# A change to a kernel

A Trainium2 kernel in raw Bass. Each change is traced through the code before it is run; then its result is given, and at the end why.

## The inputs

From the reference program:

~~~python
D_MODEL = 1024
BATCH = 1
SEQ = 128
DEPTH = 2
DEC_BATCH = 1
DEC_SEQ = 256
PAST_LEN = 128
GRID_W = 64
Q_BLOCK = 128
ROPE_BASE = 10000.0
NORM_EPS = 1e-6
DIFF_HEADS = 4
DIFF_QK_DIM = 32
DIFF_V_DIM = 2 * DIFF_QK_DIM
MLA_HEADS = 4
MLA_Q_RANK = 256
MLA_KV_RANK = 128
MLA_NOPE_DIM = 64
MLA_ROPE_DIM = 32
MLA_V_DIM = 64
GQA_HEADS = 8
GQA_KV_HEADS = 2
GQA_HEAD_DIM = 64
GQA_GROUP = GQA_HEADS // GQA_KV_HEADS
MIX_WIDTH = DIFF_HEADS * DIFF_V_DIM + MLA_HEADS * MLA_V_DIM + GQA_HEADS * GQA_HEAD_DIM
IN_SIZES = (DIFF_HEADS * 2 * DIFF_QK_DIM, DIFF_HEADS * 2 * DIFF_QK_DIM, DIFF_HEADS * DIFF_V_DIM,
            MLA_Q_RANK, MLA_KV_RANK, MLA_ROPE_DIM,
            GQA_HEADS * GQA_HEAD_DIM, GQA_KV_HEADS * GQA_HEAD_DIM, GQA_KV_HEADS * GQA_HEAD_DIM)
PEER_HEADS = 8
PEER_N_KEYS = 128
PEER_N_EXPERTS = PEER_N_KEYS * PEER_N_KEYS
PEER_KEY_DIM = 256
PEER_TOPK = 16
PEER_BLOCK = 128
kernel_name = "hybrid_diffusion_peer_trunk_step"
~~~

The reference program's inputs, by name, type and shape:

~~~text
x_prompt: float32 [1, 128, 1024]
x_sample: float32 [1, 256, 1024]
c: float32 [1, 1024]
cache_diff_k: float32 [1, 2, 128, 4, 2, 32]
cache_diff_v: float32 [1, 2, 128, 4, 64]
cache_mla_ckv: float32 [1, 2, 128, 128]
cache_mla_krope: float32 [1, 2, 128, 32]
cache_gqa_k: float32 [1, 2, 128, 2, 64]
cache_gqa_v: float32 [1, 2, 128, 2, 64]
c_ctx: float32 [1024]
w_mod: float32 [2, 1024, 6144]
b_mod: float32 [2, 6144]
w_in: float32 [2, 1024, 1952]
diff_lambda: float32 [2, 4, 32]
diff_subln_g: float32 [2, 64]
mla_q_norm_g: float32 [2, 256]
mla_kv_norm_g: float32 [2, 128]
mla_w_uq: float32 [2, 256, 384]
mla_w_ukv: float32 [2, 128, 512]
gqa_q_norm_g: float32 [2, 64]
gqa_k_norm_g: float32 [2, 64]
w_out: float32 [2, 1024, 1024]
ln1_g: float32 [2, 1024]
ln1_b: float32 [2, 1024]
ln2_g: float32 [2, 1024]
ln2_b: float32 [2, 1024]
peer_wq: float32 [2, 1024, 2048]
peer_keys: float32 [2, 8, 2, 128, 128]
peer_u: float32 [2, 16384, 1024]
peer_v: float32 [2, 16384, 1024]
~~~

## The kernel

This version passes the check below. Parts that the changes do not touch are left out, as marked.

~~~python
import itertools
import math
from contextlib import ExitStack
import concourse.bass as bass
from concourse import mybir
F32 = mybir.dt.float32
I32 = mybir.dt.int32
U32 = mybir.dt.uint32
ALU = mybir.AluOpType
ACT = mybir.ActivationFunctionType
X = mybir.AxisListType.X
P = 128
D = 1024
KT = D // P
L = 2
# ... lines 16 to 18 left out
ALPHA = (2 * L) ** 0.25
# ... lines 20 to 22 left out
SLOTS = R_HEADS * TOPK
AQ, AK, AV, CQ, CKV, KR, GQ, GK, GV, WIN = 0, 256, 512, 768, 1024, 1152, 1184, 1696, 1824, 1952
# ... lines 25 to 28 left out
IN_C = WIN // IN_T
OUT_T = 4
WQ_T = 8
MOD_T = 4
UQ_N = 384
# ... lines 34 to 47 stand in the diff
AREA = KV + 4224
# ... lines 49 to 56 stand in the diff
    return c / len(win_pieces(x[1], x[2])) if x[0] == "win" else c
PREP_PIECES = {"P": 2, "S": 4}
HEAD_TURNS = 3
SOON = 3
WIN_ORDER = (3, 4, 5, 6, 7, 0, 1, 2)
def ln1_steps(l, s, b):
    return [("ln1", l, s, b, 0), ("h_t", l, s, b, 0)]
# ... lines 64 to 85 left out
def key_steps(l, s):
    out = [("k_t", l, s, b, 0) for b in BLOCKS[s]]
    if s == "S":
        out += [("cache_t", l, s, 0, 0)]
    return out + [("kv_mla", l, s, 0, 0)]
def block_steps(l, s, b):
    out = [("q_t", l, s, b, 0), ("q_rope", l, s, b, 0), ("qm_t", l, s, b, 0)]
# ... lines 93 to 99 stand in the diff
            out += [("topk", l, s, b, n - 2)]
        if n - 2 == R_HEADS // 2 - 1:
            out += [("pick", l, s, b, i) for i in (0, 1)]
        if n == WQ_T - 1:
            out += [("idx_t", l, s, b, 0)]
    return out + [("topk", l, s, b, R_HEADS - 1)] + [("pick", l, s, b, i) for i in (2, 3)] + [("idx_t", l, s, b, 1)]
def mod_steps(l, rows_=range(6)):
    return [("mod", l, "", row, c) for row in rows_ for c in range(MOD_T)]
def fill(steps, fillers, after):
    out, todo, due = [], list(fillers), 0
    for x in steps:
        out.append(x)
        due += after.get(x[0], 0)
        out += todo[:int(due)]
        todo, due = todo[int(due):], due % 1
    return out + todo
BEHIND = 4
LEAD = PART + 2 * BEHIND
BLEND = "u" * LEAD + ("vvvv" + "uuuu") * ((SLOTS - LEAD) // 4) + "v" * (SLOTS - (SLOTS - LEAD))
# ... lines 119 to 124 stand in the diff
    acts_due = []
    ahead = [0.0] + list(itertools.accumulate(PACE[kind] for kind in BLEND[4:]))
    def gathers_to(n):
        while sum(count.values()) < n:
            at = sum(count.values())
            kind = BLEND[at]
            k = count[kind]
            run = len(BLEND[at:n]) - len(BLEND[at:n].lstrip(kind))
            if kind == "v":
                run = -(-run // 4) * 4
            run = min(run, k // PART * PART + PART - k)
            if kind == "u" and acts_due:
                run = min(run, acts_due[0] - k)
            out.append((kind, l, "", b, (k, run)))
            count[kind] += run
            if acts_due and (count["u"] == acts_due[0] or kind == "v" and count["u"] == SLOTS):
                out.append(("act", l, "", b, acts_due.pop() // PART - 1))
            if kind == "u" and count[kind] % PART == 0:
                out.append(("gelu", l, "", b, count[kind] // PART - 1))
                acts_due.append(count[kind] + BEHIND)
    gathers_to(4)
    for x in side:
        out.append(x)
        done += 0 if x in beside else cost_of(x)
        gathers_to(4 + sum(w <= ahead[-1] * done / cost + 1e-6 for w in ahead[1:]))
# ... lines 150 to 156 stand in the diff
    p, s1, s2 = ln1_steps(0, "P", 0), ln1_steps(0, "S", 1), ln1_steps(0, "S", 2)
    win = win_steps(0, "P")
    first = mod_steps(0, (1, 0))
    steps = [("cond", 0, "", 0, 0)] + first[:2] + p[:1] + first[2:] + [("madd", 0, "", 0, 0), ("cols", 0, "", 0, 0)] + p[1:]
    steps += win[:1] + s1[:1] + win[1:2] + s2[:1] + win[2:]
    prompt = key_steps(0, "P") + block_steps(0, "P", 0)
    mix, norm = prompt.index(("mix", 0, "P", 0, 0)), prompt.index(("ln_h", 0, "P", 0, 0))
    cut = prompt.index(("pick", 0, "P", 0, 1)) + 1
    project = prompt.index(("wout", 0, "P", 0, OUT_T - 1)) + 1
# ... lines 166 to 172 stand in the diff
    search = fill(prompt[cut:], project, {"topk": 1, "pick": 2})
    steps += weave(0, 0, search + [x for x in sample if x[0] != "win"] + key_steps(0, "S") + block_steps(0, "S", 1), project)
    steps += weave(0, 1, fins(0, 0) + block_steps(0, "S", 2) + mod_steps(1, (4, 5)) + [("cols", 1, "", 0, 1)])
    steps += weave(0, 2, fins(0, 1) + ln1_steps(1, "P", 0) + win_steps(1, "P") + ln1_steps(1, "S", 1) + key_steps(1, "P") + block_steps(1, "P", 0))
    soon = [("win", 1, "S", n, 0) for n in WIN_ORDER[:SOON]]
# ... lines 178 to 184 stand in the diff
        l, b = divmod(i, 3)
        at = next(j for j, x in enumerate(steps) if x[0] == "h_t" and x[1] == l and x[3:] == (b, 2))
        if i > 0:
            was = divmod(i - 1, 3)
            at = max(at, next(j for j, x in enumerate(steps) if x[0] == "v" and (x[1], x[3]) == was and x[4][0] >= H_BACK))
# ... lines 190 to 219 stand in the diff
assert all(early_mod(x) for x in MODS[:EARLY])
def route_banks(e, mm):
    return (mm + 1, mm) if e == 1 else (mm, mm + (e < WQ_T))
def banks_used(x):
    kind, l, s, i, e = x
    if early_mod(x):
        return 0, 0
    if kind == "heads":
        return int(e < MATS), int(2 <= e < MATS + 2)
    if kind == "route":
        return (e < WQ_T) + (e > 0), 0
    return {"idx_t": (0, 1), "act": (0, 1), "cond": (0, 1), "mod": (1, 0), "cols": (1, 0), "row": (2, 0), "h_t": (0, 2), "k_t": (0, 2), "q_t": (1, 2), "qm_t": (0, 1),
            "cache_t": (0, 2), "kv_mla": (4 + KEYS.get(s, 0), 0), "win": (1, 0), "wout": (1, 0)}.get(kind, (0, 0))
def walk():
    mm = t = slot = 0
    for x in STEPS:
        yield x, mm, t, slot
        a, b = banks_used(x)
        mm, t = mm + a, t + b
        if x[0] in "uv":
            slot += x[4][1]
GATHERS = [(x[0], (3 * x[1] + x[3]) * SLOTS + x[4][0] + i) for x in STEPS if x[0] in "uv" for i in range(x[4][1])]
def column(i):
    return i // PART * PART + i % 4 * (PART // 4) + i % PART // 4
def spare_slot(what, first):
    kind, l, i = what
    if l > 0 or first > STEPS.index(("topk", 0, "P", 0, R_HEADS - 1)):
        return None
    if kind == "win" and i in WIN_ORDER[3:5]:
        return WRING + WIN_ORDER.index(i) - 3
# ... lines 250 to 252 left out
def load_plan():
    at = list(enumerate(STEPS))
    steps_at = {x: i for i, x in at}
    tiles = []
    for i, (kind, l, s, b, e) in at:
        if kind == "mod" and not early_mod((kind, l, s, b, e)):
            tiles.append([("mod", l, MOD_T * b + e), i, i])
# ... lines 260 to 266 left out
            tiles.append([("wout", l, e), i, i])
# ... lines 268 to 273 left out
    for n, tile in enumerate(tiles):
# ... lines 275 to 278 left out
        turns[slot] = turns.get(slot, 0) + 1
# ... lines 280 to 282 left out
        elif slot == WRING + 2:
            issue = STEPS.index(("wout", 0, "P", 0, 0)) + 1
        used[slot] = last
        tile += [slot, turns[slot], issue - 1]
        assert issue <= first, (what, issue, first)
        out.append((issue, first, "tile", n, what))
    for l in range(L):
        ends = [i for i, x in at if x[0] == "heads" and x[1] == l - 1 and x[3] == 2]
        out.append((max(ends) + 2 if ends else 0, max(ends) + 3 if ends else len(STEPS), "cache", l, ("cache", l)))
    return sorted(out, key=lambda x: (x[0], x[1])), tiles
def trunk_program(nc, t_in, t_out):
    with ExitStack() as ctx:
        def sb(name, shape, dt=F32):
            return ctx.enter_context(nc.sbuf_tensor(name, shape, dt))
        def ps(name, shape):
            return ctx.enter_context(nc.psum_tensor(name, shape, F32))
        def sem(name):
# ... lines 300 to 306 stand in the diff
        tok = sb("tok", [P, D])
        tmp = sb("tmp", [P, 1280])
        area = sb("area", [P, AREA])
        cache = sb("cache", [P, CA_N])
        ident = sb("ident", [P, P])
        iota = sb("iota", [P, TOPK])
        rope = sb("rope", [P, 2, 192])
        gain = sb("gain", [P, L, G_N])
        neglam = sb("neglam", [P, L])
        small = sb("small", [P, 64])
        newton = sb("newton", [P, 24])
        neg_max = sb("neg_max", [P, MATS])
        row_sum = sb("row_sum", [P, MATS])
        csp = sb("csp", [P, KT, 62])
        mods = sb("mods", [P, D])
        mod_t = sb("mod_t", [P, L, 2, KT, 4])
        sel = sb("sel", [P, 32])
        plus = sb("plus", [P, 8])
        i16 = sb("i16", [P, 16, TOPK], U32)
        bi = sb("bi", [P, R_HEADS, TOPK], U32)
        bit = sb("bit", [P, SLOTS], U32)
        eidx = sb("eidx", [P, 2, SLOTS], I32)
        gate = sb("gate", [P, 2, SLOTS])
        eidx_t = sb("eidx_t", [P, 2, P], I32)
        dots = sb("dots", [P, SLOTS])
        acts = sb("acts", [P, 2, TOKS, PART])
# ... lines 333 to 339 stand in the diff
        def cut(t, at, shape):
            n = int(math.prod(shape))
            v = t[:, at:at + n]
            if len(shape) == 2:
                v = v.rearrange("p (a b) -> p a b", b=shape[1])
# ... lines 345 to 352 left out
        def views(first, last, *shapes):
            out, at = [], first
            for shape in shapes:
                out.append(cut(area, at, shape))
                at += int(math.prod(shape))
            assert at <= last, (at, last)
# ... lines 359 to 367 left out
        dlam = cut(area, 0, (L, P))
        cond_rows = area[0:2 * KT, L * P:L * P + P]
        cond_e = area[0:2 * KT, L * P + P:L * P + 2 * P]
        t1, t2 = tmp[:, 0:640], tmp[:, 640:1280]
        tile_slots = [wt[:, i, :] for i in range(WRING)] + [area[:, KV + i * WIN:KV + (i + 1) * WIN] for i in range(2)]
        tile_slots += [area[:, 0:WT]]
        first_norm = {1: wide[:, WIN:WIN + D], 2: wide[:, WIN + D:WIN + 2 * D]}
        def mod_place(k):
            if k <= MOD_RING:
                return k, 1
            return (k - 1 - MOD_RING) % MOD_RING, (k - 1 - MOD_RING) // MOD_RING + 2
        def mod_slot(k):
            i = mod_place(k)[0]
            if i == MOD_RING:
                return wide[:, 2048:4096]
            return expert[:, 2 * i:2 * i + 2, :].rearrange("p a d -> p (a d)")
        const_in = sem("const_in")
# ... lines 385 to 391 stand in the diff
        mod_added = sem("mod_added")
        mod_landed = [sem(f"mod_landed{i}") for i in range(MOD_RING + 1)]
        first_ready = sem("first_ready")
        mods_summed = sem("mods_summed")
        xp_in = sem("xp_in")
        x_in = sem("x_in")
        mm_full = sem("mm_full")
        mm_free = sem("mm_free")
# ... lines 400 to 416 left out
        idx_ready = sem("idx_ready")
        landed = [sem(f"landed{i}") for i in range(RING)]
# ... lines 419 to 427 left out
        acc_read = sem("acc_read")
        y_ready = sem("y_ready")
        y_stored = sem("y_stored")
        v_seq = sem("v_seq")
# ... lines 432 to 442 left out
        def _(sp):
            for dst, src in ((ident[:], t_in["ident"]), (cond_rows, t_in["cond"])):
                sp.dma_start(dst, src).then_inc(cond_in, 16)
            sp.dma_start(x[:, 0, :], t_in["x_prompt"]).then_inc(xp_in, 16)
            sp.wait_ge(mods_zero, 1)
            for ll in range(L):
                for st in range(2):
                    sp.dma_start(mods[16 * ll + st:16 * ll + 12:2, :], t_in["b_mod"][ll]).then_inc(mods_in, 16)
# ... lines 451 to 453 left out
            for i, (_, _, ring, n, what) in enumerate(loads):
                if ring == "tile":
                    to, free_at = tile_uses[n][3], tile_uses[n][5]
                    if free_at >= 0:
                        sp.wait_ge(mm_free, mm_after[free_at])
                    src = t_in["w_" + what[0]][what[1], what[2]]
                    sp.dma_start(tile_slots[to][:, 0:src.shape[-1]], src).then_inc(w_in_slot[to], 16)
                if i == WRING - 1:
                    for dst, src in ((x[:, 1, :], t_in["x_sample"][0:P, :]), (x[:, 2, :], t_in["x_sample"][P:2 * P, :])):
                        sp.dma_start(dst, src).then_inc(x_in, 16)
                if i == WRING + 1:
                    for dst, src in ((gain[:], t_in["gain"].partition_broadcast(P)),
                                     (dlam, t_in["dlam"].partition_broadcast(P)), (rope[:], t_in["rope"]),
                                     (iota[:], t_in["iota"])):
                        sp.dma_start(dst, src).then_inc(const_in, 16)
                if ring == "cache":
                    if n > 0:
                        end = max(i for i, y in enumerate(STEPS) if y[0] == "wout" and y[1] == n - 1 and y[3] == 2 and y[4] == 0)
                        sp.wait_ge(mm_free, mm_after[end])
                    sp.dma_start(cache[:], t_in["cache"][n]).then_inc(cache_in, 16)
            ys = 0
            for b, dst in ((0, t_out["y_prompt"]), (1, t_out["y_sample"][0:P, :]), (2, t_out["y_sample"][P:2 * P, :])):
                ys += 1
                sp.wait_ge(y_ready, ys)
                sp.dma_start(dst, x[:, b, :]).then_inc(y_stored, 16)
            sp.wait_ge(y_stored, 16 * ys)
        @block.gpsimd
        def _(pool):
            table = t_in["experts"].rearrange("e (h d) -> (e h) d", h=2)
            pool.memset(mods[:], 0.0).then_inc(mods_zero, 1)
            for k, (_, l, _, row, c) in enumerate(MODS[:EARLY]):
                if k == MOD_RING + 1:
                    pool.wait_ge(mm_free, mm_after[tile_uses[WRING + 1][2]])
# ... lines 487 to 489 left out
                pool.dma_start(mod_slot(k), t_in["w_mod"][l, MOD_T * row + c]).then_inc(mod_landed[mod_place(k)[0]], 16)
# ... lines 491 to 497 left out
            for (kind, l, s, b, e), mm, t, slot in walk():
# ... lines 499 to 503 left out
                for k in range(k0, k0 + n):
                    g = slot + k - k0
                    if kind == "u" and k % HALF == 0:
                        halves += 1
                        pool.wait_ge(idx_ready, halves)
# ... lines 509 to 513 left out
                    if kind == "u":
                        at = eidx[:, part(l, b), k:k + 1]
                    else:
                        at = eidx_t[:, part(l, b), column(k):column(k) + 1]
                    pool.indirect_dma_start(expert[:, g % RING, :], None, table, bass.IndirectOffsetOnAxis(at, 0)
                                            ).then_inc(landed[g % RING], 16)
        @block.tensor
        def _(pe):
# ... lines 522 to 525 left out
            def mm_bank(u):
                if u >= 2:
                    pe.wait_ge(mm_free, u - 1)
                return mmb[u % 2]
# ... lines 530 to 539 left out
            for (kind, l, s, b, e), mm, t, slot in walk():
# ... lines 541 to 544 left out
                cols = slice(j * P, (j + 1) * P)
# ... lines 546 to 549 left out
                if kind == "mod":
# ... lines 551 to 554 left out
                    if early:
# ... lines 556 to 560 left out
                        begun.add(e // 2)
                    else:
                        bank = mm_bank(mm)
                        w, at_c, fresh = weights(), 0, True
                    at = 30 - 16 * l - 2 * b
                    for kt in range(KT):
                        q = 32 * (kt % 4)
                        m = pe.matmul((acc if early else bank)[q:q + 32, at_c:at_c + 256], csp[:, kt, at:at + 32],
                                      w[:, kt * 256:(kt + 1) * 256],
                                      start=fresh and kt < 4, stop=kt >= 4, skip_group_check=True)
                    m.then_inc(mod_full if early else mm_full, 1)
                if kind == "madd":
                    sums += 1
                    begun = set()
                if kind == "cols":
                    pe.wait_ge(mods_summed, sums)
                    if n("mods", 0) > EARLY:
                        pe.wait_ge(mod_added, n("mods", 0) - EARLY)
                    bank = mm_bank(mm)
                    at = 16 * l + 6 * e
                    for kt in range(KT):
                        m = pe.matmul(bank[:, 4 * kt:4 * kt + 4], mods[:, kt * P:(kt + 1) * P], sel[:, at:at + 4],
                                      start=True, stop=True)
                    m.then_inc(mm_full, 1)
                if kind == "row":
# ... lines 586 to 593 stand in the diff
                        pe.wait_ge(first_ready, b)
                        src = first_norm[b]
                    else:
                        pe.wait_ge(tok_ready, n("tok"))
                        src = tok[:]
                    for half in range(2):
                        bank = t_bank(t + half)
                        for q in range(4):
                            c = 4 * half + q
                            m = pe.transpose(bank[:, q * P:(q + 1) * P], src[:, c * P:(c + 1) * P], ident[:])
                        m.then_inc(t_full, 1)
                if kind == "win":
# ... lines 606 to 610 left out
                    bank, w = mm_bank(mm), w_win[b]
# ... lines 612 to 615 left out
                    m.then_inc(mm_full, 1)
                if kind == "wout":
                    if e == 0:
                        pe.wait_ge(t_free, t)
                    bank = mm_bank(mm)
# ... lines 621 to 624 left out
                    m.then_inc(mm_full, 1)
                if kind == "k_t":
                    pe.wait_ge(prep_done, n("prep"))
                    pe.wait_ge(mm_free, mm)
# ... lines 629 to 635 left out
                if kind == "q_t":
# ... lines 637 to 651 left out
                    m.then_inc(mm_full, 1)
                if kind == "qm_t":
                    if s == "S":
                        pe.wait_ge(roped, n("roped"))
                    else:
                        pe.wait_ge(mm_free, mm)
# ... lines 658 to 669 left out
                if kind == "kv_mla":
                    pe.wait_ge(t_free, t)
                    ukv = weights()[:, 0:UKV_N].rearrange("p (h c) -> p h c", h=4)
                    for h in range(4):
                        bank = mm_bank(mm + h)
                        pe.matmul(bank[0:64, 0:K], ukv[:, h, 0:64], ckvT[:, 0:K], start=True, stop=True
                                  ).then_inc(mm_full, 1)
                    for kb in range(KB):
                        bank = mm_bank(mm + 4 + kb)
                        pe.matmul(bank[:, 0:256], ckvT[:, kb * P:(kb + 1) * P], ukv[:, :, 64:128], start=True, stop=True
                                  ).then_inc(mm_full, 1)
                if kind == "heads":
                    if e == 0:
                        pe.wait_ge(mm_free, mm)
# ... lines 684 to 698 left out
                    def turns(m, u):
                        bank = t_bank(u)
                        pe.wait_ge(mm_free, at_mm[m] + 1)
# ... lines 702 to 731 left out
                if kind == "route":
# ... lines 733 to 736 left out
                    def queries():
# ... lines 738 to 743 left out
                        m.then_inc(mm_full, 1)
                        at_wq[e] = at_q, w
                    def scored():
                        use, w = at_wq[e - 1]
                        bank = mm_bank(at_s)
                        pe.wait_ge(mm_free, use + 1)
# ... lines 750 to 752 left out
                        m.then_inc(mm_full, 1)
# ... lines 754 to 759 left out
                if kind == "idx_t":
                    pe.wait_ge(idx_ready, 2 * (3 * l + b) + e + 1)
# ... lines 762 to 776 left out
                if kind == "v":
                    k0, cnt = e
                    for k in range(k0, k0 + cnt, 4):
                        g = slot + k - k0
                        q, c = k // PART, k % PART // 4
                        if k == 0 and 3 * l + b > 0:
                            pe.wait_ge(acc_read, 3 * l + b)
# ... lines 784 to 787 left out
                        at = 32 * c
                        for half, i in itertools.product(range(2), range(4)):
                            cs = slice(half * 512, half * 512 + 512)
                            if half == 0:
                                pe.wait_ge(landed[(g + i) % RING], 16 * ((g + i) // RING + 1))
# ... lines 793 to 798 left out
        def _(act):
            n = counter()
            def link(ins):
                ins.then_inc(a_seq, 1)
                act.wait_ge(a_seq, n("a_seq"))
            def mm_copy(dst, src_of, u):
                act.wait_ge(mm_full, n("mm_full"))
                act.activation(dst, src_of(mmb[u % 2]), ACT.Copy).then_inc(mm_free, 1)
            def weigh(src, buf):
# ... lines 808 to 812 left out
                act.sem_inc(strip_ready, 1)
# ... lines 814 to 819 left out
            for (kind, l, s, b, e), mm, t, slot in walk():
                B = BLOCKS.get(s, ())
                NB, KB = len(B), KEYS.get(s, 0)
                K = KB * P
                j = max(b - 1, 0)
                cols = slice(j * P, (j + 1) * P)
# ... lines 826 to 830 left out
                if (kind, l, s) == ("k_t", 0, "P"):
                    act.wait_ge(lam_dots, 2 * L)
                    act.activation(small[:, 8:8 + 2 * L], small[:, 0:2 * L], ACT.Exp).then_inc(lam_exp, 1)
                if kind == "mod" and not early_mod((kind, l, s, b, e)):
                    n("mm_full")
                    act.wait_ge(mod_added, n("mods"))
# ... lines 837 to 848 stand in the diff
                if kind == "h_t" and e != 1:
                    act.wait_ge(mm_free, at_cols[l, e // 2] + 1)
                    c = mod_t[:, l, e // 2]
                    st = int(b > 0)
                    for half in range(2):
                        bank = t_wait(t + half)
                        for q in range(4):
                            kt = 4 * half + q
# ... lines 857 to 859 left out
                if kind == "h_t" and e == 1:
                    for half in range(2):
                        bank = t_wait(t + half)
                        act.activation(hT[:, 4 * half:4 * half + 4, b * P:(b + 1) * P],
                                       bank[:].rearrange("p (a c) -> p a c", a=4), ACT.Copy).then_inc(t_free, 1)
                if kind == "win":
# ... lines 866 to 868 left out
                    dst = wide[:, j0 * WIN:j1 * WIN].rearrange("p (j c) -> p j c", j=j1 - j0)
                    mm_copy(dst[:, :, b * IN_C:(b + 1) * IN_C],
                            lambda bk: bk[:, j0 * 256:j1 * 256].rearrange("p (j c) -> p j c", j=j1 - j0)[:, :, 0:IN_C], mm)
                if kind == "prep" and e == PREP_PIECES[s] - 1:
                    n("prep_out")
                if kind == "k_t":
# ... lines 875 to 877 left out
                    act.activation(ckvT[:, cols], bank[:, 384:512], ACT.Copy).then_inc(t_free, 1)
# ... lines 879 to 882 left out
                if kind == "q_t":
                    routed = n("routed", 2) - 2
                    if routed > 0:
                        act.wait_ge(idx_ready, routed)
# ... lines 887 to 912 left out
                if kind == "heads":
# ... lines 914 to 920 left out
                    if 0 <= m < MATS:
                        act.wait_ge(nmax_ready, n("nmax"))
                        act.activation(E[:, m % 2, 0:K], mmb[at_mm[m] % 2][:, 0:K], ACT.Exp, bias=neg_max[:, m:m + 1],
                                       accum_out=row_sum[:, m:m + 1]).then_inc(mm_free, 1)
                    if 2 <= e < MATS + 2:
                        turned(e - 2, t)
                if kind == "wout" and e == 0 and s == "P":
                    act.wait_ge(prep_done, n("prep_out", 0))
                    act.wait_ge(mm_free, mm)
# ... lines 930 to 949 left out
                if kind == "pick" and e % 2 == 1:
                    act.wait_ge(gate_diff, n("gate"))
                    half = gate[:, part(l, b), e // 2 * SLOTS // 2:(e // 2 + 1) * SLOTS // 2]
                    act.activation(half, half, ACT.Exp).then_inc(gate_exp, 1)
# ... lines 954 to 965 left out
                if kind == "act":
# ... lines 967 to 973 left out
                    act.sem_inc(t_free, 1)
            act.wait_ge(kv_stored, n("kv_out", 0))
        @block.vector
        def _(v):
            n = counter()
            def link(ins):
                ins.then_inc(v_seq, 1)
                v.wait_ge(v_seq, n("v_seq"))
            def inv_sqrt(dst, src, scale):
                w = src.shape[-1]
                link(v.tensor_scalar(newton[:, 0:w], src, scale, EPS, ALU.mult, ALU.add))
                newton_steps(dst)
            def newton_steps(dst):
                w = dst.shape[-1]
                val, t = newton[:, 0:w], newton[:, 12:12 + w]
                link(v.tensor_scalar(t.bitcast(U32), val.bitcast(U32), 1, None, ALU.logical_shift_right))
                link(v.tensor_scalar(dst.bitcast(U32), t.bitcast(U32), -1.0, float(0x5F3759DF), ALU.mult, ALU.add))
                for _ in range(3):
                    link(v.tensor_tensor(t, dst, dst, ALU.mult))
                    link(v.scalar_tensor_tensor(out=t, in0=t, scalar=-0.5, in1=val, op0=ALU.mult, op1=ALU.mult))
                    link(v.scalar_tensor_tensor(out=dst, in0=t, scalar=1.5, in1=dst, op0=ALU.add, op1=ALU.mult))
            def moments(src):
                for c in range(2):
                    link(v.bn_stats(small[:, 16 + 6 * c:22 + 6 * c], src[:, c * 512:(c + 1) * 512]))
                link(v.bn_aggr(small[:, 28:30], small[:, 16:28]))
                val, t, y = newton[:, 0:1], newton[:, 12:13], small[:, 30:31]
                link(v.tensor_scalar(val, small[:, 29:30], EPS, -2.0 ** 26, ALU.add, ALU.mult))
                link(v.tensor_scalar(t.bitcast(U32), val.bitcast(U32), 1, None, ALU.logical_shift_right))
                link(v.tensor_scalar(y.bitcast(U32), t.bitcast(U32), -1.0, float(0x5F3759DF + (1 << 30)), ALU.mult, ALU.add))
                for three in (3.0, 12.0, 768.0):
                    link(v.scalar_tensor_tensor(out=t, in0=y, scalar=y, in1=val, op0=ALU.mult, op1=ALU.mult))
                    link(v.scalar_tensor_tensor(out=y, in0=t, scalar=three, in1=y, op0=ALU.add, op1=ALU.mult))
# ... lines 1006 to 1016 stand in the diff
            def rms(p, c0, c1, g0, l, scale):
                link(v.scalar_tensor_tensor(out=p[:, c0:c1], in0=p[:, c0:c1], scalar=scale,
                                            in1=gain[:, l, g0:g0 + c1 - c0], op0=ALU.mult, op1=ALU.mult))
            def head_squares(p, heads):
                w = heads * 64
                link(v.tensor_tensor(t1[:, 0:w], p, p, ALU.mult))
                link(v.tensor_reduce(small[:, 34:34 + heads], t1[:, 0:w].rearrange("p (h d) -> p h d", d=64), X, ALU.add))
            def head_rms(p, heads, gains):
                p3 = p.rearrange("p (h d) -> p h d", d=64)
                link(v.tensor_tensor(p3, p3, small[:, 34:34 + heads].unsqueeze(2).to_broadcast([P, heads, 64]), ALU.mult))
                for h0, h1, g in gains:
                    link(v.tensor_tensor(p3[:, h0:h1], p3[:, h0:h1], g.unsqueeze(1).to_broadcast([P, h1 - h0, 64]),
                                         ALU.mult))
            def rotate(p3, groups, half, table):
                w = 2 * half
                cos, sin = table[:, 0:w], table[:, w:2 * w]
                a = t1[:, 0:groups * w].rearrange("p (g w) -> p g w", w=w)
                c = t2[:, 0:groups * w].rearrange("p (g w) -> p g w", w=w)
                link(v.tensor_tensor(a, p3, cos.unsqueeze(1).to_broadcast([P, groups, w]), ALU.mult))
                link(v.tensor_tensor(c[:, :, 0:half], p3[:, :, half:w],
                                     sin[:, 0:half].unsqueeze(1).to_broadcast([P, groups, half]), ALU.mult))
                link(v.tensor_tensor(c[:, :, half:w], p3[:, :, 0:half],
# ... lines 1039 to 1047 stand in the diff
            v.wait_ge(cond_in, 32)
            id4 = ident[:].rearrange("p (g c) -> p g c", g=4)
            link(v.tensor_tensor(sel[:], id4[:, 0], id4[:, 1], ALU.add))
            link(v.tensor_tensor(sel[:], sel[:], id4[:, 2], ALU.add))
            link(v.tensor_tensor(sel[:], sel[:], id4[:, 3], ALU.add))
            scales = ident[:, 0:32].rearrange("p (l c) -> p l c", l=2)
            link(v.tensor_tensor(plus[:, 0:4].rearrange("p (l c) -> p l c", l=2), scales[:, :, 2:4], scales[:, :, 8:10],
                                 ALU.add))
            link(v.tensor_reduce(plus[:, 4:5], plus[:, 0:4], X, ALU.add))
            v.wait_ge(cond_exp, 1)
            link(v.tensor_scalar(cond_e, cond_e, 1.0, None, ALU.add))
            link(v.reciprocal(cond_e, cond_e))
            v.tensor_tensor(cond_rows, cond_rows, cond_e, ALU.mult).then_inc(cond_silu, 1)
            v.wait_ge(mods_in, 16 * 3 * L)
            link(v.tensor_scalar(mods[:], mods[:], plus[:, 4:5], None, ALU.add))
            def lambdas():
                v.wait_ge(const_in, 16 * N_CONST)
                for l in range(L):
                    for i in range(2):
                        v.tensor_tensor_reduce(t1[:, 64 * l + 32 * i:64 * l + 32 * i + 32],
                                               dlam[:, l, 64 * i:64 * i + 32], dlam[:, l, 64 * i + 32:64 * i + 64], 1.0,
                                               0.0, ALU.mult, ALU.add, small[:, 2 * l + i:2 * l + i + 1]
# ... lines 1070 to 1072 left out
            def lambda_ends():
                v.wait_ge(lam_exp, 1)
                for l in range(L):
                    link(v.tensor_scalar(neglam[:, l:l + 1], small[:, 9 + 2 * l:10 + 2 * l],
                                         small[:, 8 + 2 * l:9 + 2 * l], -lambda_init(l), ALU.subtract, ALU.add))
            full = 0
            for (kind, l, s, b, e), mm, t, slot in walk():
                B = BLOCKS.get(s, ())
                NB, KB = len(B), KEYS.get(s, 0)
                K = KB * P
                p = proj(b) if kind == "prep" else None
                full += banks_used((kind, l, s, b, e))[0] if kind != "heads" else 0
                if kind == "mod" and not early_mod((kind, l, s, b, e)):
                    k = n("late") - 1
                    cs_ = slice(e * 256, e * 256 + 256)
                    v.wait_ge(mm_full, full)
                    if k > 0:
                        v.wait_ge(mod_added, k)
                    v.tensor_tensor(mods[:, cs_], mods[:, cs_], mmb[mm % 2][:, 0:256], ALU.add).then_inc(mod_added, 1)
                if kind == "mod" and early_mod((kind, l, s, b, e)):
                    n("early")
                if kind == "madd":
                    v.wait_ge(mod_full, n("early", 0))
                    if full > 0:
                        v.wait_ge(mm_full, full)
# ... lines 1098 to 1104 stand in the diff
                    lambda_ends()
                if kind == "ln1":
                    if l == 0:
                        v.wait_ge(x_in if b > 0 else xp_in, 32 if b > 0 else 16)
                    if l == 0 and b > 0:
                        normed(first_norm[b], x[:, b, :])
                        v.sem_inc(first_ready, 1)
                    else:
                        v.wait_ge(t_free, t)
                        normed(tok[:], x[:, b, :])
                        v.sem_inc(tok_ready, 1)
# ... lines 1116 to 1118 left out
                if kind == "prep":
                    if e != 2:
                        v.wait_ge(mm_free, at_win[{0: 4, 1: 7, 3: 2}[e]] + 1)
                    at = 58 + 2 * max(b - 1, 0)
                    two = small[:, at:at + 2]
# ... lines 1124 to 1126 left out
                    if e == 1:
                        head_squares(p[:, GQ:GV], 10)
                        link(v.tensor_scalar(newton[:, 0:1], two[:, 0:1], 1.0 / (CKV - CQ), EPS, ALU.mult, ALU.add))
                        link(v.tensor_scalar(newton[:, 1:2], two[:, 1:2], 1.0 / (KR - CKV), EPS, ALU.mult, ALU.add))
# ... lines 1131 to 1141 left out
                    if e == PREP_PIECES[s] - 1:
                        v.sem_inc(prep_done, 1)
                if kind == "q_rope" and s == "S":
                    v.wait_ge(mm_free, mm)
                    rotate(qm.rearrange("p (h d) -> p h d", d=96)[:, :, 64:96], 4, 16, rope[:, b - 1, 0:64])
                    v.sem_inc(roped, 1)
                if kind == "heads":
# ... lines 1149 to 1156 left out
                    for m0 in {11: (0,), 19: (8,), 22: (16,)}.get(e, ()):
# ... lines 1158 to 1160 left out
                        link(v.reciprocal(small[:, 46:46 + cnt], row_sum[:, m0:m0 + cnt]))
                        dst = od if m0 == 0 else tok[:, 64 * (m0 - 4):64 * (m0 - 4 + cnt)]
                        v.tensor_tensor(dst.rearrange("p (h d) -> p h d", d=64),
                                        ob[:, 0:64 * cnt].rearrange("p (h d) -> p h d", d=64),
                                        small[:, 46:46 + cnt].unsqueeze(2).to_broadcast([P, cnt, 64]),
# ... lines 1166 to 1168 left out
                    if e == 13:
                        pair = od.rearrange("p (h c d) -> p h c d", c=2, d=64)
                        link(v.scalar_tensor_tensor(out=diff.rearrange("p (h d) -> p h d", d=64), in0=pair[:, :, 1],
                                                    scalar=neglam[:, l:l + 1], in1=pair[:, :, 0],
                                                    op0=ALU.mult, op1=ALU.add))
                        head_squares(diff, 4)
                    if e == 15:
                        inv_sqrt(small[:, 34:38], small[:, 34:38], 1.0 / 64)
                    if e == 17:
                        head_rms(diff, 4, ((0, 4, gain[:, l, G_SUB:G_KV]),))
                if kind == "mix":
                    v.sem_inc(tok_ready, 1)
                    n("tok")
# ... lines 1182 to 1197 stand in the diff
                    n("tok")
                if kind == "route" and e > 0:
                    if e == 1:
                        at_scores = {}
                    at_scores[e - 1] = route_banks(e, mm)[1]
                if kind == "topk":
                    v.wait_ge(mm_free, at_scores[e] + 1)
# ... lines 1205 to 1212 left out
                    v.sem_inc(topk_done, 1)
# ... lines 1214 to 1219 left out
                    link(v.tensor_tensor(cand, v16[:, 2 * e, :].unsqueeze(2).to_broadcast([P, 16, 16]),
                                         v16[:, 2 * e + 1, :].unsqueeze(1).to_broadcast([P, 16, 16]), ALU.add))
# ... lines 1222 to 1226 left out
                if kind == "pick":
# ... lines 1228 to 1246 left out
                    if i == 1:
# ... lines 1248 to 1260 left out
                        v.wait_ge(gate_exp, n("gate"))
# ... lines 1262 to 1266 left out
                        v.sem_inc(idx_ready, 1)
                if kind == "u":
# ... lines 1269 to 1271 left out
                    for k in range(k0, k0 + cnt):
                        g = slot + k - k0
                        r = g % RING
                        v.wait_ge(landed[r], 16 * (g // RING + 1))
                        v.tensor_tensor_reduce(expert[:, r, :], expert[:, r, :], hb[:], 1.0, 0.0,
                                               ALU.mult, ALU.add, dots[:, k:k + 1]).then_inc(dot_ready, 1)
# ... lines 1278 to 1281 left out
                if kind == "gelu":
                    v.wait_ge(dot_ready, SLOTS * (3 * l + b) + PART * (e + 1))
                    link(v.tensor_tensor(poly, xs, xs, ALU.mult))
                    link(v.tensor_scalar(poly, poly, 0.044715 * GELU_C, GELU_C, ALU.mult, ALU.add))
                    v.tensor_tensor(poly, poly, xs, ALU.mult).then_inc(tanh_in, 1)
                if kind == "act":
# ... lines 1288 to 1291 left out
                    link(v.scalar_tensor_tensor(out=th, in0=th, scalar=1.0, in1=xs, op0=ALU.add, op1=ALU.mult))
                    v.tensor_tensor(acts[:, e % 2], th.unsqueeze(1).to_broadcast([P, TOKS, PART]),
                                    gate[:, part(l, b), sl].unsqueeze(1).to_broadcast([P, TOKS, PART]), ALU.mult
                                    ).then_inc(act_ready, 1)
                if kind == "idx_t" and e == 1:
                    at_idx_t = t
# ... lines 1298 to 1315 stand in the diff
_OUTS = (("y_prompt", (P, D)), ("y_sample", (2 * P, D)), ("diff_k", (L, P, 256)), ("diff_v", (L, P, 256)),
         ("mla_ckv", (L, P, 128)), ("mla_krope", (L, P, 32)), ("gqa_k", (L, P, 128)), ("gqa_v", (L, P, 128)))
def _tiled(w, width):
    import numpy as np
    layers, rows, cols = w.shape
    v = w.reshape(layers, rows // P, P, cols // width, width)
    return np.ascontiguousarray(v.transpose(0, 3, 2, 1, 4)).reshape(layers, cols // width, P, rows // P * width)
# ... lines 1323 to 1381 left out
~~~

## The check

Each version is built for the chip and then run in the instruction-level simulator with its race detector on. The run must end, and the outputs must be finite and agree with the reference within bounds. A version can fail by a data race, a semaphore race, a deadlock, NaN or inf, wrong values, a read of memory that it has not written, or a refusal by the build. The simulator fills memory that was never written with NaN and refuses most reads of bytes that still belong to an earlier tile.

## Change 1, to the kernel above

~~~diff
--- before.py
+++ after.py
@@ -34,14 +34,13 @@
 UKV_N = 512
 MATS = 20
 SCALE = [32 ** -0.5] * 8 + [96 ** -0.5] * 4 + [64 ** -0.5] * 8
-RING = 15
+RING = 17
 WRING = 3
 HALF = SLOTS // 2
 PART = SLOTS // 4
 TOKS = P // PART
 STRIP = PART * PART // TOKS
 GELU_C = (2 / math.pi) ** 0.5
-RROWS = 2
 BLOCKS = {"P": (0,), "S": (1, 2)}
 KEYS = {"P": 1, "S": 3}
 KV = 3840
@@ -49,8 +48,8 @@
 def lambda_init(l):
     return 0.8 - 0.6 * math.exp(-0.3 * l)
 COST = {"mod": 2.8, "madd": 1.3, "cols": 1.5, "ln1": 5.5, "h_t": 2.5, "win": 6.8, "prep": (1.2, 7, 2.6, 3), "k_t": 2, "q_t": 4, "q_rope": 1.5,
-        "qm_t": 1, "cache_t": 2, "kv_mla": 5, "heads": 2, "mix": 1, "wout": 3.6, "ln_x": (2.5, 5.2, 2.5),
-        "ln_h": 5.2, "route": 1.5, "topk": 4.7, "pick": (4.4, 6.5, 4.4, 6.5), "fin": (1.3, 6.5, 2.5), "idx_t": 1}
+        "qm_t": 1, "cache_t": 2, "kv_mla": 5, "heads": 2, "mix": 1, "wout": 3.6, "ln_x": (2.5, 5.2, 1.3, 1.3), "row": 0.5,
+        "ln_h": 5.2, "route": 1.5, "topk": 4.7, "pick": (4.4, 6.5, 4.4, 6.5), "fin": (1.3, 6.5, 1.3, 1.3), "idx_t": 1}
 def cost_of(x):
     c = COST[x[0]]
     c = c[x[4]] if type(c) is tuple else c
@@ -93,7 +92,7 @@
     out += [("heads", l, s, b, i) for i in range(MATS + HEAD_TURNS)]
     out += [("mix", l, s, b, 0), ("h_t", l, s, b, 1)]
     out += [("wout", l, s, b, n) for n in range(OUT_T)]
-    out += [("ln_x", l, s, b, i) for i in range(3)] + [("ln_h", l, s, b, 0), ("h_t", l, s, b, 2)]
+    out += [("ln_x", l, s, b, i) for i in range(4)] + [("ln_h", l, s, b, 0), ("h_t", l, s, b, 2)]
     for n in range(WQ_T + 1):
         out += [("route", l, s, b, n)]
         if n >= 2:
@@ -119,6 +118,7 @@
 H_BACK = 96
 PACE = {"u": 0.5, "v": 1.0}
 def weave(l, b, side, beside=()):
+    side = with_rows(side) + [("row", l, "", b, gate_row(l, b))]
     out = []
     cost, done = sum(cost_of(x) for x in side if x not in beside), 0
     count = {"u": 0, "v": 0}
@@ -150,7 +150,7 @@
     gathers_to(2 * SLOTS)
     return out
 def fins(l, b):
-    return [("fin", l, "", b, i) for i in range(3)]
+    return [("fin", l, "", b, i) for i in range(4)]
 def early_mod(x):
     return x[0] == "mod" and (x[1] == 0 or x[3] < 4)
 def plan():
@@ -166,7 +166,8 @@
     rest = mod_steps(0, (5,)) + mod_steps(1, range(4))
     steps += fill(prompt[:mix], mod_steps(0, (2,)) + [("madd", 0, "", 0, 1)] + mod_steps(0, (3, 4)) + rest[:2],
                   {"k_t": 1, "kv_mla": 1, "q_t": 1, "qm_t": 2, "heads": 0.45})
-    steps += prompt[mix:project] + [("madd", 0, "", 0, 2), ("cols", 0, "", 0, 1)] + fill(prompt[project:norm], s1[1:] + s2[1:] + rest[2:4], {"ln_x": 2})
+    steps += prompt[mix:project] + [("madd", 0, "", 0, 2), ("cols", 0, "", 0, 1)]
+    steps += with_rows(fill(prompt[project:norm], s1[1:] + s2[1:] + rest[2:4], {"ln_x": 1.5}))
     steps += fill(prompt[norm:cut], rest[4:] + [("madd", 0, "", 0, 3), ("cols", 1, "", 0, 0)], {"route": 1, "topk": 0.5, "pick": 4})
     sample = win_steps(0, "S")
     project = [x for x in sample if x[0] == "win"]
@@ -178,7 +179,7 @@
     steps += weave(1, 0, fins(0, 2)[:1] + soon + fins(0, 2)[1:] + ln1_steps(1, "S", 2) + win_steps(1, "S") + key_steps(1, "S")
                    + block_steps(1, "S", 1), soon)
     steps += weave(1, 1, fins(1, 0) + block_steps(1, "S", 2))
-    steps += weave(1, 2, fins(1, 1)) + fins(1, 2)
+    steps += weave(1, 2, fins(1, 1)) + with_rows(fins(1, 2))
     return with_h(steps)
 def with_h(steps):
     for i in range(3 * L):
@@ -190,30 +191,19 @@
         assert at < steps.index(("u", l, "", b, (0, 4)))
         steps = steps[:at + 1] + [("h_b", l, "", b, 0)] + steps[at + 1:]
     return steps
+def gate_row(l, b):
+    return 16 * l + 10 + int(b > 0)
 def rows_wanted(x):
     kind, l, s, b, e = x
     st = {"P": 0, "S": 1}.get(s, int(b > 0))
     return tuple(16 * l + (2 * r + st if r < 6 else 6 + r) for r in
-                 {("ln_x", 0): (2,), ("ln_x", 2): (6, 7), ("fin", 0): (5,), ("fin", 2): (8, 9)}.get((kind, e), ()))
+                 {("ln_x", 0): (2,), ("ln_x", 2): (6,), ("ln_x", 3): (7,), ("fin", 2): (8,), ("fin", 3): (9,)}.get((kind, e), ()))
 def with_rows(steps):
-    def after(i, x):
-        kind, l, s, b, e = x
-        if kind == "fin":
-            return i - 2 if e == 0 else steps.index((kind, l, s, b, 0))
-        return steps.index({0: ("wout", l, s, b, OUT_T - 2), 2: ("ln_x", l, s, b, 0)}[e])
-    put, released = {}, []
-    for i, x in enumerate(steps):
-        for j in rows_wanted(x):
-            mods = [m for m, y in enumerate(steps) if y[0] == "mod" and y[1] == j // 16 and y[3] == j % 16 // 2]
-            if mods and early_mod(steps[mods[-1]]):
-                mods = [next(m for m, y in enumerate(steps) if y[0] == "madd" and m > mods[-1])]
-            at = max([after(i, x)] + mods[-1:]) + 1
-            assert at <= i and (len(released) < RROWS or released[-RROWS] < at), (x, j)
-            released.append(i)
-            put.setdefault(at, []).append(("row", x[1], "", 0, j))
-    return [y for i, x in enumerate(steps) for y in put.get(i, []) + [x]]
-STEPS = with_rows(plan())
+    return [y for x in steps for y in [("row", x[1], "", 0, j) for j in rows_wanted(x)] + [x]]
+STEPS = plan()
 MODS = [x for x in STEPS if x[0] == "mod"]
+for at, step in enumerate(STEPS):
+    assert step[0] != "row" or all(STEPS.index(y) < at for y in MODS if y[1] == step[4] // 16 and y[3] == step[4] % 16 // 2)
 EARLY = sum(early_mod(x) for x in MODS)
 SUMS = sum(x[0] == "madd" for x in STEPS)
 MOD_RING = RING // 2
@@ -300,7 +290,6 @@
             return ctx.enter_context(nc.semaphore(name))
         expert = sb("expert", [P, RING, D])
         wt = sb("wt", [P, WRING, WT])
-        rows = sb("rows", [P, RROWS, D])
         x = sb("x", [P, 3, D])
         hT = sb("hT", [P, KT, 3 * P])
         wide = sb("wide", [P, 4096])
@@ -333,7 +322,8 @@
         gelu = sb("gelu", [P, 2, PART])
         strip = sb("strip", [P, 2, 4, STRIP])
         acc = ps("acc", [P, D])
-        mmb = [ps(f"mmb{i}", [P, 512]) for i in range(2)]
+        mm2 = ps("mmb", [P, D])
+        mmb = [mm2[:, 512 * i:512 * (i + 1)] for i in range(2)]
         hb = ps("hb", [P, D])
         trb = ps("trb", [P, 512])
         ob = ps("ob", [P, 512])
@@ -385,7 +375,6 @@
         cache_in = sem("cache_in")
         w_in_slot = [sem(f"w_in_slot{i}") for i in range(WRING + 3)]
         cond_in = sem("cond_in")
-        rows_used = sem("rows_used")
         mods_zero = sem("mods_zero")
         mods_in = sem("mods_in")
         mod_full = sem("mod_full")
@@ -586,8 +575,9 @@
                     pe.wait_ge(mods_summed, sums)
                     if n("mods", 0) > EARLY:
                         pe.wait_ge(mod_added, n("mods", 0) - EARLY)
-                    for half in range(2):
-                        pe.matmul(mm_bank(mm + half)[:], sel[:, e:e + 1].to_broadcast([P, P]),
+                    for u in (mm, mm + 1):
+                        half = u % 2
+                        pe.matmul(mm_bank(u), sel[:, e:e + 1].to_broadcast([P, P]),
                                   mods[:, half * 512:half * 512 + 512], start=True, stop=True).then_inc(mm_full, 1)
                 if kind == "h_t":
                     if l == 0 and b > 0 and e == 0:
@@ -837,12 +827,15 @@
                     if mm > 0:
                         act.wait_ge(mm_free, mm)
                     act.sem_inc(mm_free, 1)
-                if kind == "row":
-                    k = n("rows") - 1
-                    if k >= RROWS:
-                        act.wait_ge(rows_used, k - RROWS + 1)
-                    for half in range(2):
-                        mm_copy(rows[:, k % RROWS, half * 512:half * 512 + 512], lambda bk: bk[:], mm + half)
+                if kind == "row" and e != gate_row(l, b):
+                    n("mm_full", 2)
+                if kind == "row" and e == gate_row(l, b):
+                    act.wait_ge(idx_ready, n("gate", 0))
+                    if l == L - 1 and b > 0:
+                        act.wait_ge(y_ready, b)
+                    for u in (mm, mm + 1):
+                        half = u % 2
+                        mm_copy(tmp[:, half * 512:half * 512 + 512], lambda bk: bk[:], u)
                 if kind == "cols":
                     mm_copy(mod_t[:, l, e], lambda bk: bk[:, 0:4 * KT].rearrange("p (a c) -> p a c", c=4), mm)
                     at_cols[l, e] = mm
@@ -1006,11 +999,12 @@
             def normed(dst, src):
                 moments(src)
                 link(v.tensor_scalar(dst, src, small[:, 28:29], small[:, 30:31], ALU.subtract, ALU.mult))
-            def affine(dst, z, gain_row, bias_row):
-                link(v.scalar_tensor_tensor(out=z, in0=z, scalar=small[:, 28:29], in1=gain_row(), op0=ALU.subtract,
-                                            op1=ALU.mult))
-                link(v.scalar_tensor_tensor(out=dst, in0=z, scalar=small[:, 30:31], in1=bias_row(), op0=ALU.mult,
-                                            op1=ALU.add))
+            def affine_gain(z):
+                link(v.scalar_tensor_tensor(out=z, in0=z, scalar=small[:, 28:29], in1=row(), op0=ALU.subtract, op1=ALU.mult))
+                row_used()
+            def affine_bias(dst, z):
+                link(v.scalar_tensor_tensor(out=dst, in0=z, scalar=small[:, 30:31], in1=row(), op0=ALU.mult, op1=ALU.add))
+                row_used()
             def squares(p, c0, c1, dst):
                 link(v.tensor_tensor_reduce(t1[:, 0:c1 - c0], p[:, c0:c1], p[:, c0:c1], 1.0, 0.0,
                                             ALU.mult, ALU.add, dst))
@@ -1039,9 +1033,10 @@
                                      sin[:, half:w].unsqueeze(1).to_broadcast([P, groups, half]), ALU.mult))
                 link(v.tensor_tensor(p3, a, c, ALU.add))
             def row():
-                k = n("row") - 1
-                v.wait_ge(mm_free, at_row[k] + 2)
-                return rows[:, k % RROWS, :]
+                v.wait_ge(mm_full, at_row[n("row") - 1])
+                return mm2[:]
+            def row_used():
+                v.sem_inc(mm_free, 2)
             at_idx_t = at_act_t = None
             at_win = {}
             at_row = []
@@ -1098,7 +1093,10 @@
                     v.tensor_tensor(mods[:], mods[:], acc[:], ALU.add).then_inc(mods_summed, 1)
                     v.wait_ge(mods_summed, n("sums"))
                 if kind == "row":
-                    at_row.append(mm)
+                    at_row.append(full)
+                    if e == gate_row(l, b):
+                        at_row.pop()
+                        at_gate = mm
                 if (kind, l, b, e) == ("prep", 0, 0, 0):
                     lambdas()
                 if (kind, l, s, e) == ("heads", 0, "P", 4):
@@ -1182,16 +1180,17 @@
                 if kind == "ln_x":
                     y = tok[:]
                     if e == 0:
-                        v.wait_ge(mm_free, mm)
+                        v.wait_ge(mm_free, mm - 2)
                         link(v.tensor_tensor(y, y, row(), ALU.mult))
+                        row_used()
                         link(v.scalar_tensor_tensor(out=y, in0=x[:, b, :], scalar=ALPHA, in1=y,
                                                     op0=ALU.mult, op1=ALU.add))
-                        v.sem_inc(rows_used, 1)
                     if e == 1:
                         moments(y)
                     if e == 2:
-                        affine(x[:, b, :], y, row, row)
-                        v.sem_inc(rows_used, 2)
+                        affine_gain(y)
+                    if e == 3:
+                        affine_bias(x[:, b, :], y)
                 if kind == "ln_h":
                     normed(tok[:], x[:, b, :])
                     v.sem_inc(tok_ready, 1)
@@ -1298,18 +1297,18 @@
                 if kind == "fin":
                     z = tmp[:, 0:D]
                     if e == 0:
-                        r = row()
+                        v.wait_ge(mm_free, at_gate + 2)
                         v.wait_ge(slot_done, SLOTS * (3 * l + b + 1))
-                        v.tensor_tensor(z, acc[:], r, ALU.mult).then_inc(acc_read, 1)
+                        v.tensor_tensor(z, acc[:], z, ALU.mult).then_inc(acc_read, 1)
                         v.wait_ge(acc_read, n("acc"))
-                        v.sem_inc(rows_used, 1)
                     if e == 1:
                         link(v.scalar_tensor_tensor(out=z, in0=x[:, b, :], scalar=ALPHA, in1=z,
                                                     op0=ALU.mult, op1=ALU.add))
                         moments(z)
                     if e == 2:
-                        affine(x[:, b, :], z, row, row)
-                        v.sem_inc(rows_used, 2)
+                        affine_gain(z)
+                    if e == 3:
+                        affine_bias(x[:, b, :], z)
                         if l == L - 1:
                             v.sem_inc(y_ready, 1)
 N_CONST = 4
~~~

### Trace

1. The hunks in order.
- Constants: `RING` goes 15 to 17, so `MOD_RING = RING // 2` goes 7 to 8. `RROWS` goes.
- `COST`, `block_steps`, `fins`: `ln_x` and `fin` become four parts, and `row` gets a cost.
- `weave`, `plan`: `with_rows` is applied inside them, and a gate row is appended to each weave's side.
- `with_rows`: rows now stand directly before their user.
- SBUF: `rows` is removed. PSUM: two `mmb` tensors become one `mm2` [P, 1024] with slices.
- Semaphores: `rows_used` is removed.
- PE `row`: halves are picked by `u % 2`.
- ACT `row`: only the gate row is copied, into `tmp`.
- DVE: `affine` is split, `row()` reads `mm2` in PSUM, and `row_used` adds 2 to `mm_free`. `ln_x` and `fin` follow.

2. Space. `expert` grows by 2 x 1024 x 4 = 8192 bytes per partition, and `rows` was 2 x 1024 x 4 = 8192 bytes. The SBUF sum is unchanged. PSUM holds acc 2, mm2 2, hb 2, trb 1, ob 1 = 8 banks, as before.

3. Does each half of a row land in the right place? For mm = 6, u = 6 gives half 0 in bank 0 and u = 7 gives half 1 in bank 1. For mm = 7, u = 7 gives half 1 in bank 1, then u = 8 gives half 0 in bank 0. In both cases `mm2[:]` holds columns 0 to 1023 in order. Each matmul still writes 512 fp32, one bank. This closes by `half = u % 2`.

4. Operands. `affine_gain` takes `z` from SBUF and `row()` from PSUM. `ln_x` 0 takes `tok` and PSUM. `fin` 0 takes `acc` from PSUM and `z` from SBUF. The Trainium skill's PSUM page allows a VectorE instruction one PSUM tensor input, and each has one. The gate row goes through `tmp` for that reason.

5. Can `mm_free`, now raised by ACT and DVE, be met by the wrong increment? Take a row at mm = 10. PE writes use 10 after `mm_free` >= 9 and use 11 after `mm_free` >= 10, so all ten earlier uses are free before the second matmul. DVE waits for `mm_full` >= 12 when `full` is 12, reads, then adds 2, making 12. Use 12 needs `mm_free` >= 11, which only that addition supplies. ACT's next increment belongs to use 12 and comes after it. `full` leaves out heads in the printed line; their counting lies in lines left out, and the late `mod` wait relies on the same counter. The handover orders itself. `ln_x` 0 waits for `mm - 2`, the count before its own row, so it does not wait on itself.

6. ACT's counting: a non-gate row does `n("mm_full", 2)` without a wait, matching two PE increments. A gate row counts two through `mm_copy`. No drift.

7. Is `tmp` free when the gate row is copied? ACT waits on `idx_ready` up to the pick count. In a weave with a block, `fins` comes before that block's picks on the in-order DVE code, so `fin`'s linked uses of `tmp` are over. For l = 1, b = 1 and b = 2 the wait is `y_ready` >= b, raised after `fins(1, 0)` and `fins(1, 1)`. `fin` 0 then waits for `mm_free` >= `at_gate + 2`. The new row accesses appear ordered.

8. Ring use in gathers is taken by `g % RING` and `16 * (g // RING + 1)` on both sides, so 17 is consistent there.

9. Next, `MOD_RING` = 8. `mod_place(k)` returns k itself for k <= 8, so k = 0..7 use `expert` rows 0 to 15, inside 17, and k = 8 uses `wide[:, 2048:4096]`. Then k = 9 reuses place 0. Before the change k = 7 was the one in `wide`, and k = 8 reused place 0. Which step is k = 8, and what else uses `wide` then?

10. The order of `MODS`: `first = mod_steps(0, (1, 0))` gives 8 steps, k = 0..7, all before the first `madd`. k = 8 is the first of `mod_steps(0, (2,))`, put by `fill(prompt[:mix], ...)` after the first `k_t`. Between them stand `madd`, `cols`, `win[:1] + s1[:1] + win[1:2] + s2[:1] + win[2:]`. So `ln1` of blocks 1 and 2 runs before `mod` k = 8.

11. Those `ln1` steps do `normed(first_norm[b], x[:, b, :])`. `first_norm[1]` is `wide` 1952 to 2975 and `first_norm[2]` is 2976 to 3999. The k = 8 slot is 2048 to 4095. They overlap in 2048 to 3999. With the old value, k = 7 was read by PE before the first `madd`, and DVE's `v.wait_ge(mod_full, n("early", 0))` there covered that read before `first_norm` was written.

12. Does anything order the k = 8 DMA against DVE's writes? In the printed code Pool issues `pool.dma_start(mod_slot(k), ...)`, and its printed extra wait is only at `k == MOD_RING + 1`, now k = 9. DVE's chain before `first_norm` is the first `madd`, with 8 early mods, and `x_in`. Neither includes `mod_landed[8]`; PE's k = 8 matmul stands later. The DMA and the DVE write can overlap. Lines 487 to 489 are left out, so a further Pool wait cannot be seen.

13. Could a hidden wait rescue it? `first_norm` is written before `mod` k = 8 in step order, and is read by `h_t` from `s1[1:] + s2[1:]`, placed after `prompt[mix:project]`. k = 8 must be landed and multiplied before the `madd` 1 in `prompt[:mix]`. Both contents are needed at once in the same bytes. A DMA before the norm loses weights; one after it loses the norm. No delay on Pool fits both, so values would be wrong even if every access were ordered.

14. Forecast. The row rework closes. The certain fault is the overlap at `wide` 2048 to 3999 moved in by `RING = 17`. On the printed waits its first form is an unordered DMA write against DVE writes of `first_norm[1]`, a data race. Wrong values rank second, for a detector that misses it or a hidden wait that orders it. Deadlock and a build refusal find no support.

Verdict before the run: it fails with a data race (chance of passing: 4 in 100).

### Result

The version failed with a data race.

~~~text
RaceCondition: Single-core race (core 0)
WRITE(wide) without proper synchronization with prior op WRITE(wide) that updates mod_landed8 to 16, but this WRITE only waited on mod_landed8 >= 0. The prior op is SDMA packets on SWDGE queue 0 (qPoolDynamic) engines 0,1,2,3,4,5,6,7,8,9,10,11,12,13,14,15 (#8 on engine 0).
Prior Instruction I-330 :  PL DMACopy out=[dt.float32@wide_set+2048:[[4096, 128], [1, 2048]]] in=[dt.float32@in_w_mod_set+2097152:[[2048, 128], [1, 2048]]] queue=qPoolDynamic mode=Copy oob_is_err=True cce_op=AluOpType.bypass single_packet=False ant_dge_precooked=False  update:S[mod_landed8]+=16
Current Instruction I-14894 : DVE TensorScalarPtr wait:S[v_seq]>=33 out=[dt.float32@wide_set+1952:[[4096, 128], [1, 1024]]] in=[dt.float32@x_set+1024:[[3072, 128], [1, 1024]], dt.float32@small_set+28:[[64, 128], [1, 1]], dt.float32@small_set+30:[[64, 128], [1, 1]]] op0=AluOpType.subtract reverse0=False op1=AluOpType.mult reverse1=False apply_transpose=False is_tensor_scalar_addr=False is_scalar_tensor_tensor=False is_tensor_tensor_scan=False negate_second_output=False  update:S[v_seq]++1
~~~

## Trying a fix

Steps 9 to 12 found this. The message's `mod_landed8` DMA fills `wide` 2048 to 4095, and I-14894 is `normed` writing `first_norm[1]` from 1952. Step 13 rules out a wait, so the `wide` load must again be k = 7, inside the first eight: `MOD_RING` must be 7.

~~~diff
--- before.py
+++ after.py
@@ -207,5 +207,5 @@
 EARLY = sum(early_mod(x) for x in MODS)
 SUMS = sum(x[0] == "madd" for x in STEPS)
-MOD_RING = RING // 2
+MOD_RING = 2 * MOD_T - 1
 assert all(early_mod(x) for x in MODS[:EARLY])
 def route_banks(e, mm):
~~~

`MOD_T` is 4, so `MOD_RING` is 7 while `RING` stays 17. k = 7 goes to `wide` and is multiplied before the first `madd`, which precedes `first_norm`; k = 8 reuses place 0. Mod weights fill `expert` rows 0 to 13, so no memory is added. The remaining risk is a left-out Pool line that ties `MOD_RING` to `RING`, or a fault in the row rework that this race hid; its printed counts close. Chance of passing: 88 in 100.

The patched version passed the check.

The run confirms the one-line patch in the simulator; it was not run on a chip. It cures the overlap without an added wait and keeps `RING = 17` and the row rework. It gives up the eighth modulation place in `expert`: rows 14 to 16 take no modulation weights. With the rest of the code as it is, 6 would not serve: it also puts the `wide` load inside the first eight, but Pool's wait at `k == MOD_RING + 1` would then stand before the load of k = 7. The first `madd` needs that load, while the wait asks for the use of a weight tile that comes after this `madd`, so by the printed lines the kernel would deadlock. Moving `first_norm` was not ruled out. The passing run tests the row rework only together with this patch.

## Why change 1 failed

The deciding rule is that an engine's write to bytes that an earlier DMA writes needs proper synchronization with that DMA, and it comes from the message; that both contents are wanted at once comes from the code. Before the change the first `madd` protected these lines: DVE's wait on `mod_full` there covered the `wide` tile's last read ahead of the norms.

By the code, a chip is harmed too: either the norm overwrites landed weights or a late DMA overwrites the norm.

The trace in hindsight. Steps 9 to 12 decided it, and they hold: they name the moved `wide` slot and the missing order before `first_norm[1]`.

Step 12 rested on left-out lines 487 to 489. The message settles that doubt: it names the DMA as the prior op, so no Pool wait held it behind the norm, and the wait value of 0 shows that DVE did not wait for it.

Step 5 leaned on the left-out counting of heads, and step 7 on left-out lines of the picks and of the buffer views, where other uses of `tmp` could stand. The patched version keeps the row rework, so both close in the simulator only; their order on a chip is not run. Step 13's wrong values are not run either.

To carry over. When a ring depth changes, recompute every constant derived from it, with the waits placed by that constant, and see which tile now falls in a borrowed buffer. Then compare that tile's load and last read with the buffer's other writers and readers.
